# A change to a kernel

A Trainium2 kernel in raw Bass. Each change is traced through the code before it is run; then its result is given, and at the end why.

## The inputs

From the reference program:

~~~python
D_MODEL = 1024
BATCH = 1
SEQ = 1024
DEPTH = 1
CHUNK = 64
Q_BLOCK = 128
PLE_DIM = 256
DEEPNORM_ALPHA = (2 * DEPTH) ** 0.25
DEEPNORM_BETA = (8 * DEPTH) ** -0.25
LN_EPS = 1e-5
RMS_EPS = 1e-6
MIX_WIDTH = D_MODEL
HEAD_DIM = 64
POOL_WIDTH = MIX_WIDTH // 4
POOL_GROUPS = 4
POOL_GROUP_DIM = POOL_WIDTH // POOL_GROUPS
POOL_WINDOWS = (2, 4, 8, 16)
SSD_WIDTH = 3 * MIX_WIDTH // 8
SSD_HEADS = SSD_WIDTH // HEAD_DIM
SSD_GROUPS = 2
SSD_STATE = 128
SSD_CONV = 4
SSD_XBC_WIDTH = SSD_WIDTH + 2 * SSD_GROUPS * SSD_STATE
SB_WIDTH = MIX_WIDTH - POOL_WIDTH - SSD_WIDTH
SB_HEADS = SB_WIDTH // HEAD_DIM
COL_POOL = 0
COL_Z = COL_POOL + POOL_WIDTH
COL_XBC = COL_Z + SSD_WIDTH
COL_DT = COL_XBC + SSD_XBC_WIDTH
COL_Q = COL_DT + SSD_HEADS
COL_K = COL_Q + SB_WIDTH
COL_V = COL_K + SB_WIDTH
IN_COLS = COL_V + SB_WIDTH
D_FF = ((8 * D_MODEL // 3 + 255) // 256) * 256
FFN_CONV = 3
kernel_name = 'hybrid_pool_ssd_stickbreak_deepnorm_trunk'
_drawn_inputs = setup_inputs
def setup_inputs(seed: int = 0) -> dict:
    key = jax.random.key(seed)
    ks = jax.random.split(key, 26)
    def nrm(k, shape, scale):
        return jax.random.normal(k, shape, jnp.float32) * scale
    dt0 = jnp.exp(jax.random.uniform(ks[6], (DEPTH, SSD_HEADS), jnp.float32, np.log(1e-3), np.log(1e-1)))
    return {
        'x': nrm(ks[0], (BATCH, SEQ, D_MODEL), 1.0),
        'p': nrm(ks[1], (DEPTH, BATCH, SEQ, PLE_DIM), 1.0),
        'w_in': nrm(ks[2], (DEPTH, D_MODEL, IN_COLS), D_MODEL ** -0.5),
        'pool_w': nrm(ks[3], (DEPTH, POOL_GROUPS, POOL_GROUP_DIM, POOL_GROUP_DIM), POOL_GROUP_DIM ** -0.5),
        'pool_scale': 1.0 + nrm(ks[4], (DEPTH, POOL_WIDTH), 0.1),
        'ssd_conv_w': nrm(ks[5], (DEPTH, SSD_CONV, SSD_XBC_WIDTH), SSD_CONV ** -0.5),
        'ssd_conv_b': nrm(ks[7], (DEPTH, SSD_XBC_WIDTH), 0.01),
        'ssd_dt_bias': dt0 + jnp.log(-jnp.expm1(-dt0)),
        'ssd_a_log': jnp.log(jax.random.uniform(ks[8], (DEPTH, SSD_HEADS), jnp.float32, 1.0, 16.0)),
        'ssd_d': 1.0 + nrm(ks[9], (DEPTH, SSD_HEADS), 0.1),
        'ssd_norm_w': 1.0 + nrm(ks[10], (DEPTH, SSD_WIDTH), 0.05),
        'w_out': nrm(ks[11], (DEPTH, MIX_WIDTH, D_MODEL), MIX_WIDTH ** -0.5 * DEEPNORM_BETA),
        'ln1_g': 1.0 + nrm(ks[12], (DEPTH, D_MODEL), 0.05),
        'ln1_b': nrm(ks[13], (DEPTH, D_MODEL), 0.01),
        'ffn_w_up': nrm(ks[14], (DEPTH, D_MODEL, 2 * D_FF), D_MODEL ** -0.5),
        'ffn_conv_w': nrm(ks[15], (DEPTH, FFN_CONV, 2 * D_FF), FFN_CONV ** -0.5),
        'ffn_conv_b': nrm(ks[16], (DEPTH, 2 * D_FF), 0.01),
        'ffn_w_down': nrm(ks[17], (DEPTH, D_FF, D_MODEL), D_FF ** -0.5 * DEEPNORM_BETA),
        'ln2_g': 1.0 + nrm(ks[18], (DEPTH, D_MODEL), 0.05),
        'ln2_b': nrm(ks[19], (DEPTH, D_MODEL), 0.01),
        'ple_w_gate': nrm(ks[20], (DEPTH, D_MODEL, D_MODEL), D_MODEL ** -0.5),
        'ple_w_proj': nrm(ks[21], (DEPTH, PLE_DIM, D_MODEL), PLE_DIM ** -0.5 * DEEPNORM_BETA),
    }
def setup_inputs(seed=0):
    import zlib
    import numpy as np
    out = dict(_drawn_inputs(seed))
    spreads = {}
    factors = {'pool_scale': 2.836,
     'ssd_conv_b': 8.0,
     'ssd_d': 2.94,
     'ssd_norm_w': 3.986,
     'ln1_b': 5.434,
     'ffn_conv_b': 8.0,
     'ln2_b': 5.693}
    for name, (base, spread) in spreads.items():
        noise = np.random.default_rng([zlib.crc32(name.encode()), seed]).standard_normal(out[name].shape)
        drawn = base * np.exp(spread * noise) if base else spread * noise
        out[name] = __import__('jax').numpy.asarray(drawn.astype(out[name].dtype))
    for name, factor in factors.items():
        out[name] = (out[name] * factor).astype(out[name].dtype)
    return out
~~~

## The kernel

This version passes the check below. Parts that the changes do not touch are left out, as marked.

~~~python
from contextlib import ExitStack
import numpy as np
import concourse.bass as bass
from concourse import mybir
F32 = mybir.dt.float32
F32R = mybir.dt.float32r
I32 = mybir.dt.int32
SIGN = -2 ** 31
ALU = mybir.AluOpType
ACT = mybir.ActivationFunctionType
P = 128
D = 1024
S = 1024
HALF = 512
KT = D // P
MT = S // P
# ... lines 17 to 23 left out
FF_TILES = FF // P
PER_CHUNK = 2
CHUNKS = FF_TILES // PER_CHUNK
# ... lines 27 to 56 left out
RINGS = 3
RING_OF = {}
# ... lines 59 to 134 left out
for _s, _ps in enumerate(BY_STEP):
    for _it, _part, _parts in _ps:
        if _it[0] == "tile" and _it[2] == 0 and _part == 0:
            STARTS[IN_TILES.index(_it[1])] = _s
# ... lines 139 to 145 left out
for _name in H_TILES[:7]:
    CONV_AT.append(max([evacuated_at(("tile", _name)) + 1] + [t[-1] + GATE_LAG for t in TAPS_AT[-1:]]))
    TAPS_AT.append([s for s in range(CONV_AT[-1] + 1, NTICK) if s not in SPLIT_AT][:CONV - 1])
GATE_AT = [t[-1] + 1 for t in TAPS_AT]
for _name in H_TILES[7:10]:
# ... lines 151 to 157 stand in the diff
FULL = ([(o, 0) for o in OPERANDS] + [(d, 0) for d in (D0A, D1A, D0B, D1B)] + [(A22, 0)]
        + [(o, 1) for o in OPERANDS + (A22,)])
TAIL_OPS = ([(o, 0) for o in OPERANDS + (A22,)] + [(o, 1) for o in OPERANDS + (A22,)]
            + [(d, k) for k in range(2) for d in (D0A, D1A, D0B, D1B)])
PRODUCTS = {A11: 1, S1: 2, S2: 3, S3: 4, A12: 5, S4: 6, A22: 7}
LASTC = CHUNKS - 1
X_BANK, Y_BANK = (4, 2), (0, 6)
DOWN_BANKS, LAST_BANKS = (6, 7, 2, 3), (4, 5, 0, 1)
def ops(c):
    return TAIL_OPS if c == LASTC else FULL
def position(c, o, pp):
    return ops(c).index((o, pp))
def lo_count(c, o, pp):
    return len(FULL) * (c - 1) + position(c, o, pp) + 1
def product_count(c, o, pp):
    return 14 * (c - 1) + 7 * pp + PRODUCTS[o]
# ... lines 174 to 178 left out
TAIL = TASKS.index("rm0")
# ... lines 180 to 190 left out
def build(nc, ctx, a, out):
# ... lines 192 to 200 left out
    def sem(name):
        return ctx.enter_context(nc.semaphore(name))
# ... lines 203 to 212 left out
    st = put("ln_stats", [P, MT, 16])
# ... lines 214 to 224 left out
    def over(name, shape, first, dt=F32, of=0):
        assert first + (4 * int(np.prod(shape[1:])) + of * kb) / (4 * kb) <= 28, name
        return put(name, shape, dt, slot0 + (4 * first + of) * kb)
# ... lines 228 to 251 left out
    acc = over("acc", [P, KT, S], 0)
# ... lines 253 to 261 left out
    t1h, t1l = over("t1_hi", [P, 4, HALF], 21, F32R), over("t1_lo", [P, 4, HALF], 23, F32R)
    t2h, t2l = over("t2_hi", [P, 4, HALF], 11, F32R), over("t2_lo", [P, 4, HALF], 13, F32R)
    t4h, t4l = over("t4_hi", [P, 4, HALF], 15, F32R), over("t4_lo", [P, 4, HALF], 17, F32R)
    cf = over("conv_ff", [P, 2, S], 19)
    hh = [over("h_hi%d" % i, [P, S], (25, 26)[i], F32R) for i in range(2)]
# ... lines 267 to 272 stand in the diff
    lnb = over("ln2_bias", [P, D], 12)
    on = over("o_norm", [P, 4, D], 15)
    ps = ctx.enter_context(nc.psum_tensor("ps", [P, 8, HALF], F32))
    def two(i):
        return ps[:, 2 * i:2 * i + 2, :].rearrange("p b n -> p (b n)")
    def scores(hd):
        return two(1 + hd)
# ... lines 280 to 282 left out
    def table(name):
        return tab[:, TABLES.index(name), :]
# ... lines 285 to 320 left out
    y_norm, t_full, x1_done, x1_split = sem("y_norm"), sem("t_full"), sem("x1_done"), sem("x1_split")
    u_full, u_free, sig_done = sem("u_full"), sem("u_free"), sem("sig_done")
    t_made, t_hi, t_lo, n1_read = sem("t_made"), sem("t_hi"), sem("t_lo"), sem("n1_read")
    sum_done, op_hi_done, op_lo_done = sem("sum_done"), sem("op_hi_done"), sem("op_lo_done")
    prod_full, p1_done, combined = sem("prod_full"), sem("p1_done"), sem("combined")
# ... lines 326 to 334 stand in the diff
        eng.drain().then_inc(barrier, 1)
        eng.wait_ge(barrier, 4 * k)
    def wait_evacuated(eng, p):
        eng.wait_ge(p_free[p % 2], p // 2 + 1)
    def bank_of(p):
        return ps[:, p if p < 4 else p % 2, :]
    def unit_place(n, lo):
        kind, i = UNITS[n]
        if kind == "x":
            return (xl if lo else xh)[:, i, :]
        if kind == "out":
            return (ol if lo else oh)[i][:, :]
        if kind == "p":
            return (pl if lo else ph)[:, i, :]
        if kind == "proj":
            return (pwl if lo else pwh)[:, i, :]
        return (wl if lo else wh)[:, RING_OF[n] % RINGS, :]
# ... lines 352 to 369 left out
        nc.scalar.activation(unit_place(n, False), unit_raw(n), ACT.Copy).then_inc(hi_done, 1)
    def lo(n, eng=nc.vector):
        eng.wait_ge(hi_done, n + 1)
        eng.tensor_tensor(unit_place(n, True), unit_raw(n), unit_place(n, False).bitcast(F32),
                                ALU.subtract).then_inc(split_done, 1)
# ... lines 375 to 380 stand in the diff
        return {A11: raw[:, raw_a, 0:HALF], A12: raw[:, raw_a, HALF:D], A22: raw[:, raw_b, HALF:D],
                S1: t0[:, :], S3: t0[:, :], S2: t1, S4: t1,
                D0A: dn_raw[:, 0, :], D0B: dn_raw[:, 0, :], D1A: dn_raw[:, 1, :], D1B: dn_raw[:, 1, :]}[o]
    def wait_op_raw(eng, c, o, pp, it):
# ... lines 385 to 388 left out
            eng.wait_ge(raw_in[raw_b], 16 * (loads_before[raw_b] + pair + 1) + 32 * it)
        elif o in (S1, S2, S3, S4):
            eng.wait_ge(sum_done, 4 * pair + (S1, S2, S3, S4).index(o) + 1 + 8 * it)
        else:
# ... lines 393 to 398 stand in the diff
        b = c if q >= 0 else c - 1
        o_, pp_ = ops(b)[q]
        if o_ in PRODUCTS:
            eng.wait_ge(prod_full, product_count(b, o_, pp_) + 14 * it)
        else:
            eng.wait_ge(dn_full, 16 * (b - 1 + pp_) + (8 if o_ in (D0A, D1A) else 16) + 16 * it)
    def op_hi(c, o, pp, it=0):
        wait_op_raw(nc.scalar, c, o, pp, it)
        wait_op_place(nc.scalar, c, o, pp, it)
        nc.scalar.activation(op_place(c, o, pp, False), op_raw(o), ACT.Copy).then_inc(op_hi_done, 1)
    def op_lo(c, o, pp, it=0):
        nc.vector.wait_ge(op_hi_done, lo_count(c, o, pp) + 18 * it)
        nc.vector.tensor_tensor(op_place(c, o, pp, True), op_raw(o), op_place(c, o, pp, False).bitcast(F32),
                                ALU.subtract).then_inc(op_lo_done, 1)
    def up_row(pp, r):
        b = (Y_BANK if r else X_BANK)[pp]
        return ps[:, b:b + 2, :].rearrange("p b n -> p (b n)")
# ... lines 416 to 421 left out
    def _(eng):
# ... lines 423 to 451 left out
        def load_up(c, pp, r, it=0):
# ... lines 453 to 455 left out
        def load_down(c, o, it=0):
# ... lines 457 to 465 left out
        with eng.Fori(0, CHUNKS - 2) as it:
            eng.wait_ge(op_lo_done, lo_count(1, S4, 0) + 18 * it)
            load_up(1, 1, 0, it)
            eng.wait_ge(op_lo_done, lo_count(1, D1A, 0) + 18 * it)
            load_down(0, D0B, it)
            eng.wait_ge(op_lo_done, lo_count(1, D1B, 0) + 18 * it)
            load_down(1, D0A, it)
            eng.wait_ge(op_lo_done, lo_count(1, A22, 0) + 18 * it)
            load_up(1, 1, 1, it)
            eng.wait_ge(op_lo_done, lo_count(1, S4, 1) + 18 * it)
            load_up(2, 0, 0, it)
            eng.wait_ge(op_lo_done, lo_count(1, A22, 1) + 18 * it)
            load_up(2, 0, 1, it)
        eng.wait_ge(op_lo_done, lo_count(LASTC, S4, 0))
        load_up(LASTC, 1, 0)
        eng.wait_ge(op_lo_done, lo_count(LASTC, A22, 0))
        load_up(LASTC, 1, 1)
        eng.wait_ge(prod_full, product_count(LASTC, S2, 1))
        eng.dma_start(lng[:, :], a["ln2_g"].partition_broadcast(P)).then_inc(ln_in, 16)
        eng.dma_start(lnb[:, :], a["ln2_b"].partition_broadcast(P)).then_inc(ln_in, 16)
        eng.wait_ge(op_lo_done, lo_count(LASTC, D1A, 0))
        load_down(LASTC - 1, D0B)
        eng.wait_ge(op_lo_done, lo_count(LASTC, D1B, 0))
        load_down(LASTC, D0A)
# ... lines 490 to 499 stand in the diff
    @block.tensor
    def _(eng):
        mm = nc.tensor.matmul
        def three(dst, w_hi, w_lo, x_hi, x_lo, first, last):
            mm(dst, w_hi, x_hi, start=first, stop=False)
            mm(dst, w_hi, x_lo, start=False, stop=False)
            return mm(dst, w_lo, x_hi, start=False, stop=last)
        def piece(it, part, parts):
            kind, name, h, p = it
            bank = bank_of(p)
            if part == 0 and p >= 4:
                wait_evacuated(eng, p - 2 if p >= 6 else p - 4)
            if kind == "tile":
                i = IN_TILES.index(name)
# ... lines 514 to 517 left out
                for kt in range(part * KT // parts, (part + 1) * KT // parts):
                    c = slice(kt * P, (kt + 1) * P)
                    s_ = slice(h * HALF, (h + 1) * HALF)
                    if name == "dt":
                        mm(bank, wh[:, slot, c], xh[:, kt, s_], start=kt == 0, stop=False)
                        last = mm(bank, wh[:, slot, c], xl[:, kt, s_], start=False, stop=kt == KT - 1)
# ... lines 524 to 539 left out
        def z_scores(n):
# ... lines 541 to 547 left out
            s_, qc = g % 2, slice(b * P, (b + 1) * P)
# ... lines 549 to 576 left out
        def values(i):
            _, _, g, k, kb = BANK_TASKS[i]
            eng.wait_ge(wt_out, i + 1)
            first = kb == 2 * k + 1
# ... lines 581 to 585 left out
            for hd in range(2):
                c = slice(2 * hd * P + (P if first else 0), (2 * hd + 2) * P)
                last = mm(ps[:, 7, c], vn[g % 2][:, kb, :], un[:, c], start=first and hd == 0, stop=True,
                          skip_group_check=True)
            last.then_inc(av_done, 1)
        for kt in range(KT):
            eng.wait_ge(split_done, UNIT[("x", kt)] + 1)
            c = slice(kt * P, (kt + 1) * P)
            for kind, name, h, p in PROLOGUE[:4]:
                s_ = slice(h * HALF, (h + 1) * HALF)
# ... lines 596 to 600 left out
        for it in PROLOGUE[4:]:
# ... lines 602 to 628 left out
        def out_rows(m, kts):
# ... lines 630 to 634 left out
            for kt in kts:
# ... lines 636 to 638 left out
                elif kt < 5:
                    eng.wait_ge(ssd_split, (3, 2, 4).index(kt) + 1)
# ... lines 641 to 645 left out
        for name in TASKS:
# ... lines 647 to 671 left out
            dst = bank_pair(name)
# ... lines 673 to 703 left out
            elif kind == "po":
                for h in range(2):
                    s_ = slice(h * HALF, (h + 1) * HALF)
                    last = mm(dst[:, s_], pool_w[:, i, :], ht[:, 10 + i, s_], start=True, stop=True)
            elif kind == "rm":
                for j in range(3):
# ... lines 710 to 712 left out
                    for h in range(2):
                        s_ = slice(h * HALF, (h + 1) * HALF)
                        last = mm(dst[:, s_], table("rms_%d" % j), cv[:, 3 + j, s_], start=j == 0, stop=j == 2)
            elif kind == "sp":
                for h in range(2):
                    s_ = slice(h * HALF, (h + 1) * HALF)
# ... lines 719 to 728 left out
        def back(m):
# ... lines 730 to 732 left out
            dst = two(2 + m % 2)
# ... lines 734 to 741 left out
        def column_tile(dst, slot, n, halves):
            eng.wait_ge(split_done, n + 1)
            for h in halves:
                s_ = slice(h * HALF, (h + 1) * HALF)
# ... lines 746 to 755 left out
        def proj_item(j):
            dst = two(ple_item("proj", j) % 2)
            c = slice(j * P, (j + 1) * P)
            for h in range(2):
                s_ = slice(h * HALF, (h + 1) * HALF)
# ... lines 761 to 784 left out
        def first_up(t):
            n = FFN0 + t
            dst, slot = up_row(t // 2, t % 2), RING_OF[n] % RINGS
# ... lines 788 to 791 left out
            elif t == 3:
                column_tile(dst, slot, n, (1,)).then_inc(n1_read, 1)
            column_tile(dst, slot, n, (0,) if t == 3 else (0, 1)).then_inc(u_full, 1)
        def product(c, o, pp, it=0):
            first, second = slice(0, HALF), slice(HALF, S)
            x, y = X_BANK[pp], Y_BANK[pp]
            bank, t_h, t_l = {
                A11: (x, mh[:, 0:4, first], ml[:, 0:4, first]), S1: (x + 1, t1h, t1l), S2: (y + 1, t2h, t2l),
                S3: (y, mh[:, 0:4, second], ml[:, 0:4, second]), A12: (x, mh[:, 4:8, first], ml[:, 4:8, first]),
                S4: (x + 1, mh[:, 4:8, second], ml[:, 4:8, second]), A22: (y, t4h, t4l)}[o]
            w_h, w_l = op_place(c, o, pp, False), op_place(c, o, pp, True)
            fresh = o in (A11, S1, S2, S3)
            eng.wait_ge(op_lo_done, lo_count(c, o, pp) + 18 * it)
            for kt in range(4):
                k = slice(kt * P, (kt + 1) * P)
                dst = ps[:, bank, :]
                mm(dst, w_h[:, k], t_h[:, kt, :], start=fresh and kt == 0, stop=False, skip_group_check=True)
# ... lines 809 to 831 stand in the diff
            product(c, S1, 0, it)
            eng.wait_ge(row_done, 4 * (c - 1) + 2 + 4 * it)
            if c == 1:
                eng.wait_ge(t_lo, 12)
            product(c, S2, 0, it)
# ... lines 837 to 843 left out
        def even_last(c, it=0):
            eng.wait_ge(combined, 10 * (c - 1) + 3 + 10 * it)
            product(c, A22, 0, it)
        def odd(c, it=0):
            if c == LASTC:
                eng.wait_ge(row_done, 4 * (c - 1) + 3)
            else:
                eng.wait_ge(dn_added, 16 * (c - 1) + 15 + 16 * it)
            product(c, A11, 1, it)
            if c < LASTC:
                eng.wait_ge(dn_added, 16 * (c - 1) + 16 + 16 * it)
            product(c, S1, 1, it)
            if c == LASTC:
                eng.wait_ge(row_done, 4 * (c - 1) + 4)
            product(c, S2, 1, it)
# ... lines 859 to 862 left out
            product(c, S4, 1, it)
            eng.wait_ge(combined, 10 * (c - 1) + 8 + 10 * it)
            product(c, A22, 1, it)
        def chunk(c, it=0):
            even(c, it)
# ... lines 868 to 879 stand in the diff
                eng.wait_ge(o_nrm, m - 1)
            for kt in range(KT):
                last = turn(two((1, 3)[m % 2])[:, kt * P:(kt + 1) * P], acc[:, kt, m * P:(m + 1) * P])
            last.then_inc(o_full, 1)
        for t in range(4):
            first_up(t)
        chunk(1)
        with eng.Fori(0, CHUNKS - 4) as it:
            chunk(2, it)
        chunk(LASTC - 1)
        even(LASTC)
# ... lines 891 to 903 stand in the diff
        act = nc.scalar.activation
        def evacuate(it):
            kind, name, h, p = it
            if kind == "sums":
                return
            eng.wait_ge(p_full, p + 1)
            bank = bank_of(p)
            s_ = slice(h * HALF, (h + 1) * HALF)
            if kind == "turn":
                dst = dtt[:, s_] if name == 3 else vn[0][:, 4 * h:4 * h + 4, :].rearrange("p m n -> p (m n)")
                act(dst, bank, ACT.Copy).then_inc(p_free[p % 2], 1)
            elif name in H_TILES:
# ... lines 916 to 919 left out
                act(ht[:, H_TILES.index(name), s_], bank, ACT.Copy).then_inc(p_free[p % 2], 1)
            elif name in TURNED:
                g = TURNED.index(name)
                if name == "v2":
                    eng.wait_ge(av_done, TASKS_A_PAIR)
                dst = dtt if name == "dt" else vt[g % 2]
                act(dst[:, s_], bank, ACT.Copy).then_inc(p_free[p % 2], 1)
            else:
                g = int(name[1])
                act((qh if name[0] == "q" else kh)[g % 2][:, s_], bank, ACT.Copy).then_inc(qkv_hi, 1)
# ... lines 930 to 934 left out
        for it in PROLOGUE[:4]:
# ... lines 936 to 938 left out
        for it in PROLOGUE[4:]:
# ... lines 940 to 948 left out
        def outputs(g, k):
# ... lines 950 to 952 left out
            act(sb[HEAD:P, g, q], ps[HEAD:P, 7, 2 * P:4 * P], ACT.Copy).then_inc(o_out, 1)
        for n in range(NTICK + LAG):
# ... lines 955 to 960 left out
            if n in TASK_AT:
# ... lines 962 to 964 left out
                act(pair(un[:, :]), pair(ps[:, 6, :]), ACT.Copy).then_inc(wt_out, 1)
# ... lines 966 to 1006 left out
        def task(name):
            eng.wait_ge(d_full, TASKS.index(name) + 1)
# ... lines 1009 to 1017 left out
        def exponents(h):
            eng.wait_ge(arg_done, h + 1)
            if h >= 4:
                eng.wait_ge(d_full, TASKS.index("yy0") + 1)
            elif h >= 2:
                eng.wait_ge(sb_split, 3)
                eng.wait_ge(d_full, TASKS.index("st3") + 1)
# ... lines 1025 to 1042 left out
        eng.wait_ge(d_full, TASKS.index("yy1") + 1)
# ... lines 1044 to 1068 left out
        for m in range(MT):
# ... lines 1070 to 1072 left out
            act(st[:, m, 15:16], st[:, m, 14:15], ACT.Sqrt).then_inc(v_sqrt, 1)
# ... lines 1074 to 1082 left out
        for j in range(KT):
# ... lines 1084 to 1087 left out
            act(sig[:, j % 2, :], two(item % 2), ACT.Sigmoid).then_inc(sig_done, 1)
# ... lines 1089 to 1094 left out
        def tap(c, pp, r, it=0):
# ... lines 1096 to 1100 left out
            if 2 * c + pp:
                eng.wait_ge(h_done, 2 * c + pp + 2 * it)
# ... lines 1103 to 1105 left out
        def silu(c, pp, it=0):
            eng.wait_ge(row_done, 4 * c + 2 * pp + 1 + 4 * it)
            act(cf[:, 0, :], cf[:, 0, :], ACT.Silu).then_inc(silu_ff, 1)
        def h_high(c, pp, it=0):
            eng.wait_ge(glu_done, 2 * c + pp + 1 + 2 * it)
            if 0 < c < LASTC:
                eng.wait_ge(dn_full, 16 * c + 16 * it)
            elif c == LASTC:
                eng.wait_ge(prod_full, product_count(c, S1, 1))
            act((h2h if c == LASTC else hh)[pp][:, :], cf[:, 0, :], ACT.Copy).then_inc(hh_done, 1)
        def p1_copy(c, pp, it=0):
            eng.wait_ge(prod_full, product_count(c, A11, pp) + 14 * it)
# ... lines 1118 to 1121 left out
            act(pu[:, 0, :], ps[:, X_BANK[pp], :], ACT.Copy).then_inc(p1_done, 1)
# ... lines 1123 to 1147 left out
        def chunk(c, it=0):
# ... lines 1149 to 1179 left out
        with eng.Fori(0, CHUNKS - 4) as it:
            chunk(2, it)
        chunk(LASTC - 1)
        c = LASTC
# ... lines 1184 to 1187 left out
        op_hi(c, S2, 1)
# ... lines 1189 to 1195 left out
        h_high(c, 0)
        op_hi(c, D0A, 0)
        op_hi(c, D1A, 0)
        tap(c, 1, 0)
        op_hi(c, D0B, 0)
        op_hi(c, D1B, 0)
        silu(c, 1)
# ... lines 1203 to 1214 stand in the diff
            act(on[:, m % 4, :], two((1, 3)[m % 2]), ACT.Identity, scale=st[:, m, 13:14],
                bias=st[:, m, 12:13]).then_inc(o_nrm, 1)
    @block.vector
    def _(eng):
        v = nc.vector
        chained = [0]
        def link(ins):
            chained[0] += 1
            ins.then_inc(dve_chain, 1)
            eng.wait_ge(dve_chain, chained[0])
        def evacuate(it):
            kind, name, h, p = it
            if kind == "sums":
                eng.wait_ge(p_full, p + 1)
                v.tensor_copy(sm[:, 6:8, :], ps[:, p % 2, 0:128].rearrange("p (k n) -> p k n", k=2)[:, :, 0:DTN]
                              ).then_inc(p_free[p % 2], 1)
                wait_evacuated(eng, p)
                v.tensor_tensor(sm[:, 8, :], sm[:, 7, :], sm[:, 6, :], ALU.subtract).then_inc(decay_done, 1)
            elif kind == "turn" and name == 3:
                wait_evacuated(eng, p)
                f = slice(4 * h * SSD_HEADS, 4 * (h + 1) * SSD_HEADS)
# ... lines 1236 to 1241 left out
            elif kind == "tile" and name[0] in "qk":
                g, s_ = int(name[1]), slice(h * HALF, (h + 1) * HALF)
                eng.wait_ge(qkv_hi, HI_ORDER.index((kind, name, h)) + 1)
                hi_, lo_ = (qh, ql) if name[0] == "q" else (kh, kl)
                v.tensor_tensor(lo_[g % 2][:, s_], bank_of(p), hi_[g % 2][:, s_].bitcast(F32),
                                ALU.subtract).then_inc(p_free[p % 2], 1)
# ... lines 1248 to 1258 left out
        for it in PROLOGUE[:4]:
# ... lines 1260 to 1262 left out
        for it in PROLOGUE[4:]:
            evacuate(it)
        def remains(n, hd):
# ... lines 1266 to 1272 left out
            v.tensor_tensor(w, w, z[:, 1:keys], ALU.mult).then_inc(w_done, 1)
        for n in range(NTICK + LAG):
# ... lines 1275 to 1294 left out
            for j, at in enumerate(TAPS_AT):
                if n in at:
# ... lines 1297 to 1299 left out
                    ins = v.scalar_tensor_tensor(out=cv[:, j, b:], in0=ht[:, j, :S - b],
# ... lines 1301 to 1309 left out
            if n == DT_AT + 2:
# ... lines 1311 to 1313 left out
                v.scalar_tensor_tensor(out=sm[:, 5, :], in0=sm[:, 3, :], scalar=-1.0, in1=sm[:, 4, :],
                                       op0=ALU.mult, op1=ALU.mult).then_inc(dt_v, 1)
        meet(eng, 1)
        def task(name):
            eng.wait_ge(d_full, TASKS.index(name) + 1)
# ... lines 1319 to 1324 left out
        for k in range(4):
            src, free = task("xt%d" % k)
            for c in range(2):
                ch = 2 * k + c
                ins = v.tensor_tensor(heads(xdt[:, ch, :]), heads(src[:, c * HALF:c * HALF + SSD_W]),
                                      per_head(3, ch), ALU.mult)
                (ins.then_inc(free, 1) if c else ins.then_inc(xdt_done, 1))
        def argument(h):
# ... lines 1333 to 1335 left out
            for c in range(MT):
                t = slice(c * P, (c + 1) * P)
                ins = v.scalar_tensor_tensor(out=tmp[:, t], in0=src[:, t],
# ... lines 1339 to 1341 left out
        def decayed(h):
# ... lines 1343 to 1347 left out
            v.tensor_tensor(c_, c_, cv[:, 5 + g, :], ALU.mult).then_inc(wt_done, 1)
        def gated(i):
            src, free = task("yy%d" % i)
            eng.wait_ge(silu_done, 10)
            v.scalar_tensor_tensor(out=cv[:, i, :], in0=cv[:, i, :], scalar=param("ssd_d", i), in1=src,
                                   op0=ALU.mult, op1=ALU.add).then_inc(free, 1)
            evacuated("yy%d" % i)
            v.tensor_tensor(cv[:, i, :], cv[:, i, :], ht[:, 7 + i, :], ALU.mult).then_inc(hg_done, 1)
        for g in range(PAIRS):
            v.tensor_copy(mh[:, 5 + g, :], sb[:, g, :]).then_inc(mixh, 1)
        for k in range(4):
            src, free = task("st%d" % k)
            for c in range(2 if k < 3 else 1):
# ... lines 1361 to 1364 left out
                ins = v.tensor_tensor(hs[:, ch + 1, :], hs[:, ch + 1, :], src[:, c * HALF:c * HALF + SSD_W], ALU.add)
# ... lines 1366 to 1384 left out
        for k in range(2):
            src, free = task("po%d" % k)
            eng.wait_ge(mixh, 4 + k)
            v.scalar_tensor_tensor(out=ml[:, k, :], in0=src, scalar=param("pool_scale", k),
                                   in1=mh[:, k, :].bitcast(F32), op0=ALU.mult, op1=ALU.subtract).then_inc(free, 1)
# ... lines 1390 to 1392 left out
        def normalised(k):
            i = (1, 0, 2)[k]
            src = task("sp%d" % i)[0] if k else tmp[:, :]
            v.scalar_tensor_tensor(out=cv[:, i, :], in0=cv[:, i, :], scalar=param("norm_w", i), in1=src,
                                   op0=ALU.mult, op1=ALU.mult).then_inc(nrm_done, 1)
        def mix_lo(k):
            i = (1, 0, 2)[k]
            eng.wait_ge(mixh, 6 + k)
            v.tensor_tensor(ml[:, 2 + i, :], cv[:, i, :], mh[:, 2 + i, :].bitcast(F32),
                            ALU.subtract).then_inc(ssd_split, 1)
        lo(UNIT[("out", 0)])
        src, free = task("rm0")
        v.tensor_scalar(tmp[:, :], src, 1.0 / (SSD_W // 2), RMS_EPS, ALU.mult, ALU.add).then_inc(var_done, 1)
        lo(UNIT[("out", 1)])
        eng.wait_ge(sqrt_done, 1)
        for h in range(2):
            s_ = slice(h * HALF, (h + 1) * HALF)
            v.reciprocal(tmp[:, s_], tmp[:, s_]).then_inc(rms_done, 1)
# ... lines 1411 to 1421 left out
        def statistics(m, rows):
            v.bn_stats(st[:, m, 0:6], rows[:, 0:HALF])
            link(v.bn_stats(st[:, m, 6:12], rows[:, HALF:D]))
            link(v.bn_aggr(st[:, m, 12:14], st[:, m, 0:12]))
            return v.tensor_scalar(st[:, m, 14:15], st[:, m, 13:14], LN_EPS, None, ALU.add)
        def split_x1(m):
# ... lines 1428 to 1430 left out
            v.tensor_tensor(ml[:, :, t], acc[:, :, t], mh[:, :, t].bitcast(F32), ALU.subtract).then_inc(x1_split, 1)
        for m in range(MT):
# ... lines 1433 to 1438 left out
            v.scalar_tensor_tensor(out=yn[:, m % 2, :], in0=xn[:, :], scalar=ALPHA, in1=two(m % 2),
                                   op0=ALU.mult, op1=ALU.add).then_inc(y_read, 1)
            eng.wait_ge(y_read, m + 1)
            statistics(m, yn[:, m % 2, :]).then_inc(v_eps, 1)
# ... lines 1443 to 1446 left out
            v.tensor_scalar(yn[:, m % 2, :], yn[:, m % 2, :], st[:, m, 12:13], st[:, m, 15:16], ALU.subtract,
                            ALU.mult).then_inc(y_norm, 1)
# ... lines 1449 to 1456 left out
        for j in range(KT):
            item = ple_item("proj", j)
            eng.wait_ge(sig_done, j + 1)
            if j < 4:
                eng.wait_ge(t_hi, j + 1)
                v.tensor_tensor(t1l[:, j, :], t0[:, :], t1h[:, j, :].bitcast(F32), ALU.subtract).then_inc(t_lo, 1)
            eng.wait_ge(u_full, item + 1)
            v.tensor_tensor(sig[:, j % 2, :], sig[:, j % 2, :], two(item % 2), ALU.mult).then_inc(u_free, 1)
            eng.wait_ge(u_free, 2 * j + 1)
            eng.wait_ge(t_made, 4 * min(j + 1, 4))
            v.scalar_tensor_tensor(out=acc[:, j, :], in0=acc[:, j, :], scalar=ALPHA, in1=sig[:, j % 2, :],
                                   op0=ALU.mult, op1=ALU.add).then_inc(u_free, 1)
# ... lines 1469 to 1471 left out
        def taps(c, pp, r, it=0):
            t = 2 * pp + r
            src = up_row(pp, r)
            w = PARAMS["ff_w"] + 3 * (4 * c + t)
            eng.wait_ge(row_tap, 4 * c + t + 1 + 4 * it)
            v.scalar_tensor_tensor(out=cf[:, r, 1:], in0=src[:, :S - 1], scalar=column(w + 1, 12, it),
                                   in1=cf[:, r, 1:], op0=ALU.mult, op1=ALU.add).then_inc(row_mid, 1)
            eng.wait_ge(row_mid, 4 * c + t + 1 + 4 * it)
            v.scalar_tensor_tensor(out=cf[:, r, 2:], in0=src[:, :S - 2], scalar=column(w, 12, it),
                                   in1=cf[:, r, 2:], op0=ALU.mult, op1=ALU.add).then_inc(row_done, 1)
        def glu(c, pp, it=0):
            eng.wait_ge(silu_ff, 2 * c + pp + 1 + 2 * it)
            eng.wait_ge(row_done, 4 * c + 2 * pp + 2 + 4 * it)
            v.tensor_tensor(cf[:, 0, :], cf[:, 0, :], cf[:, 1, :], ALU.mult).then_inc(glu_done, 1)
        def h_low(c, pp, it=0):
            eng.wait_ge(hh_done, 2 * c + pp + 1 + 2 * it)
            h_h, h_l = (h2h, h2l) if c == LASTC else (hh, hl)
            v.tensor_tensor(h_l[pp][:, :], cf[:, 0, :], h_h[pp][:, :].bitcast(F32), ALU.subtract).then_inc(h_done, 1)
        def combine(c, pp, step, it=0):
# ... lines 1491 to 1493 left out
            product = {1: S2, 2: S1, 3: S3, 4: S4, 5: A22}[step]
            eng.wait_ge(prod_full, product_count(c, product, pp) + 14 * it)
            if step == 1:
                eng.wait_ge(p1_done, 2 * (c - 1) + pp + 1 + 2 * it)
                ins = v.tensor_tensor(u2, p1, ps[:, y + 1, :], ALU.add)
            elif step == 2:
                eng.wait_ge(combined, n + 1 + 10 * it)
                ins = v.tensor_tensor(p1, u2, ps[:, x + 1, :], ALU.add)
            elif step == 3:
                eng.wait_ge(combined, n + 2 + 10 * it)
                ins = v.tensor_tensor(ps[:, y + 1, :], p1, ps[:, y, :], ALU.add)
            elif step == 4:
                ins = v.tensor_tensor(ps[:, x + 1, :], u2, ps[:, x + 1, :], ALU.add)
# ... lines 1507 to 1524 stand in the diff
            eng.wait_ge(t_hi, 10 + 2 * i)
            v.tensor_tensor(t4l[:, 2 * i:2 * i + 2, :], sum_4[i][:, :, :], t4h[:, 2 * i:2 * i + 2, :].bitcast(F32),
                            ALU.subtract).then_inc(t_lo, 2)
        taps(0, 0, 0)
        lo(FFN0 + 3)
        taps(0, 0, 1)
        glu(0, 0)
        h_low(0, 0)
        taps(0, 1, 0)
# ... lines 1534 to 1536 left out
        v.tensor_tensor(ml[:, 0:4, HALF:S], sum_t[1][:, :, :], mh[:, 0:4, HALF:S].bitcast(F32),
                        ALU.subtract).then_inc(t_lo, 4)
        taps(0, 1, 1)
        op_lo(1, S2, 0)
# ... lines 1541 to 1544 left out
        op_lo(1, D0A, 0)
        op_lo(1, D1A, 0)
        h_low(0, 1)
        def chunk(c, it=0):
            combine(c, 0, 1, it)
            combine(c, 0, 2, it)
            op_lo(c, D0B, 0, it)
            combine(c, 0, 3, it)
            op_lo(c, D1B, 0, it)
# ... lines 1554 to 1565 stand in the diff
            op_lo(c, S4, 1, it)
            taps(c, 0, 1, it)
            op_lo(c, A22, 1, it)
            glu(c, 0, it)
            h_low(c, 0, it)
# ... lines 1571 to 1575 left out
            op_lo(c + 1, S2, 0, it)
# ... lines 1577 to 1579 left out
            taps(c, 1, 0, it)
            combine(c, 1, 5, it)
            op_lo(c + 1, S4, 0, it)
            taps(c, 1, 1, it)
            if c + 1 < LASTC:
                op_lo(c + 1, D0A, 0, it)
            glu(c, 1, it)
            if c + 1 < LASTC:
                op_lo(c + 1, D1A, 0, it)
# ... lines 1589 to 1601 left out
        taps(c, 0, 0)
        op_lo(c, S2, 1)
# ... lines 1604 to 1606 left out
        taps(c, 0, 1)
# ... lines 1608 to 1612 left out
        h_low(c, 0)
        op_lo(c, D0A, 0)
        combine(c, 1, 3)
        op_lo(c, D1A, 0)
        combine(c, 1, 4)
        taps(c, 1, 0)
# ... lines 1619 to 1656 stand in the diff
        chained = [0]
        def link(ins):
            chained[0] += 1
            ins.then_inc(pool_chain, 1)
            eng.wait_ge(pool_chain, chained[0])
        def doubled(dst, src, k, rows, done=None):
            link(g.tensor_copy(dst[rows, :k], src[rows, :k]))
            ins = g.tensor_tensor(dst[rows, k:], src[rows, k:], src[rows, :S - k], ALU.add)
            if done is None:
                link(ins)
            else:
                ins.then_inc(done, 1)
        for j in range(10):
            eng.wait_ge(gate_done, j + 1)
            x = cv[:, j, :] if j < 7 else ht[:, j, :]
            g.tensor_tensor(x, x, ht[:, min(j, 6), :], ALU.mult).then_inc(silu_done, 1)
# ... lines 1673 to 1676 left out
        for ch in range(MT):
# ... lines 1678 to 1682 left out
            g.tensor_tensor(heads(xw[:, ch, :]), heads(xdt[:, ch, :]), per_head(8, ch),
                            ALU.mult).then_inc(xw_done, 1)
        every, upper = slice(0, P), slice(HEAD, P)
        def mean_and_rest(i):
            eng.wait_ge(pool_scaled, i + 1)
            link(g.tensor_tensor(pb[:, 0:16], pb[:, 0:16], table("pool_cnt")[:, 16 * i:16 * i + 16], ALU.mult))
            g.tensor_tensor(ht[:, 10 + i, :], pb[:, :], ht[:, 10 + i, :], ALU.subtract).then_inc(pooled, 1)
# ... lines 1690 to 1693 left out
        for k in range(PAIRS):
            eng.wait_ge(mixh, k + 1)
            g.tensor_tensor(ml[:, 5 + k, :], sb[:, k, :], mh[:, 5 + k, :].bitcast(F32),
                            ALU.subtract).then_inc(sb_split, 1)
# ... lines 1698 to 1707 left out
        for j in range(4):
            if j:
                eng.wait_ge(t_lo, j)
            g.tensor_tensor(t0[:, :], acc[:, j, hi_half], acc[:, j, lo_half], ALU.subtract).then_inc(t_made, 1)
            eng.wait_ge(t_made, 4 * j + 1)
            g.tensor_tensor(sum_t[0][:, j, :], acc[:, 4 + j, hi_half], t0[:, :], ALU.subtract).then_inc(t_made, 1)
            g.tensor_tensor(sum_t[1][:, j, :], acc[:, 4 + j, hi_half], acc[:, j, hi_half],
                            ALU.subtract).then_inc(t_made, 1)
            eng.wait_ge(t_made, 4 * j + 3)
            g.tensor_tensor(sum_4[j // 2][:, j % 2, :], acc[:, 4 + j, lo_half], sum_t[0][:, j, :],
                            ALU.subtract).then_inc(t_made, 1)
        def weight_sums(c, pp, it=0):
# ... lines 1720 to 1723 left out
            if n:
                eng.wait_ge(op_lo_done, lo_count(c if pp else c - 1, S3, 1 - pp) + 18 * it)
            g.tensor_tensor(t0[:, :], wb[:, 0:HALF], wb[:, HALF:D], ALU.add).then_inc(sum_done, 1)
            if n:
                eng.wait_ge(op_lo_done, lo_count(c if pp else c - 1, S4, 1 - pp) + 18 * it)
            eng.wait_ge(sum_done, n + 1 + 8 * it)
            g.tensor_tensor(t1, t0[:, :], wa[:, 0:HALF], ALU.subtract).then_inc(sum_done, 1)
            eng.wait_ge(op_lo_done, lo_count(c, S1, pp) + 18 * it)
            eng.wait_ge(sum_done, n + 2 + 8 * it)
            g.tensor_tensor(t0[:, :], wa[:, 0:HALF], wb[:, 0:HALF], ALU.subtract).then_inc(sum_done, 1)
            eng.wait_ge(op_lo_done, lo_count(c, S2, pp) + 18 * it)
            g.tensor_tensor(t1, wa[:, HALF:D], t1, ALU.subtract).then_inc(sum_done, 1)
        for pp in range(2):
            weight_sums(1, pp)
        with eng.Fori(0, CHUNKS - 3) as it:
            for pp in range(2):
                weight_sums(2, pp, it)
# ... lines 1741 to 1752 stand in the diff
    return w.reshape(KT, P, n, P).transpose(2, 1, 0, 3).reshape(n, P, D)
def _tables():
    i, j = np.arange(P)[:, None], np.arange(P)[None, :]
    one = lambda c: np.broadcast_to(c, (P, P)).astype(np.float32)
    cnt = np.ones((P, P), np.float32)
# ... lines 1758 to 1814 left out
~~~

## The check

Each version is built for the chip and then run in the instruction-level simulator with its race detector on. The run must end, and the outputs must be finite and agree with the reference within bounds. A version can fail by a data race, a semaphore race, a deadlock, NaN or inf, wrong values, a read of memory that it has not written, or a refusal by the build. The simulator fills memory that was never written with NaN and refuses most reads of bytes that still belong to an earlier tile.

## Change 1, to the kernel above

~~~diff
--- before.py
+++ after.py
@@ -151,7 +151,7 @@
     GATE_AT.append(max(evacuated_at(("tile", _name)) + 1, GATE_AT[-1] + 2))
 DT_AT = evacuated_at(("turn", 3)) + 1
 SUMS_AT = 2 + next(s for s, d in enumerate(DONE_AT) if any(it[0] == "sums" for it in d))
-GAIN_ON_VECTOR = (3, 5, 6, 7)
+QUARTER = 2 * P
 A11, S1, S2, S3, A12, S4, A22 = "a11", "s1", "s2", "s3", "a12", "s4", "a22"
 OPERANDS = (A11, S1, S2, S3, A12, S4)
 D0A, D1A, D0B, D1B = "d0a", "d1a", "d0b", "d1b"
@@ -267,6 +267,8 @@
     hl = [over("h_lo%d" % i, [P, S], (27, 10)[i], F32R) for i in range(2)]
     h2h = [over("last_h_hi%d" % i, [P, S], (21, 23)[i], F32R) for i in range(2)]
     h2l = [over("last_h_lo%d" % i, [P, S], (22, 24)[i], F32R) for i in range(2)]
+    last_h = over("last_w_hi", [P, 2, HALF], 13, F32R)
+    last_l = over("last_w_lo", [P, 2, HALF], 14, F32R)
     pu = over("partial", [P, 2, HALF], 8)
     dn_raw = over("down_raw", [P, 2, HALF], 9)
     lng = over("ln2_gain", [P, D], 11)
@@ -326,9 +328,8 @@
     row_tap, row_mid, row_done = sem("row_tap"), sem("row_mid"), sem("row_done")
     silu_ff, glu_done, hh_done, h_done = sem("silu_ff"), sem("glu_done"), sem("hh_done"), sem("h_done")
     dn_in, dn_full, dn_added = sem("dn_in"), sem("dn_full"), sem("dn_added")
-    ln_in, o_full, o_eps, o_sqrt, o_aff, o_nrm, o_gain, o_bias = (
-        sem("ln_in"), sem("o_full"), sem("o_eps"), sem("o_sqrt"), sem("o_aff"), sem("o_nrm"), sem("o_gain"),
-        sem("o_bias"))
+    ln_in, o_full, o_eps, o_sqrt, o_aff, o_nrm, o_bias = (
+        sem("ln_in"), sem("o_full"), sem("o_eps"), sem("o_sqrt"), sem("o_aff"), sem("o_nrm"), sem("o_bias"))
     o_last = sem("o_last")
     stored = [sem("stored%d" % i) for i in range(4)]
     def meet(eng, k):
@@ -375,6 +376,8 @@
     raw_a, raw_b = (FFN0 + 4) % RAWS, (FFN0 + 5) % RAWS
     loads_before = [sum(1 for n, u in enumerate(UNITS) if u[0] != "x" and n % RAWS == r) for r in range(RAWS)]
     def op_place(c, o, pp, lo):
+        if c == LASTC and pp and o in (D0B, D1B):
+            return (last_l if lo else last_h)[:, (D0B, D1B).index(o), :]
         s_ = (position(c, o, pp) + 4) % 6
         return (wl if lo else wh)[:, s_ // 2, s_ % 2 * HALF:(s_ % 2 + 1) * HALF]
     def op_raw(o):
@@ -393,6 +396,9 @@
             eng.wait_ge(dn_in, 64 * (c - 1 + pp) + (32 if o in (D0A, D1A) else 64) + 64 * it)
     def wait_op_place(eng, c, o, pp, it):
         q = position(c, o, pp) - 6
+        if c == LASTC and pp and o in (D0B, D1B):
+            eng.wait_ge(prod_full, product_count(c, S2, 1))
+            return
         if c == 1 and q < 0:
             eng.wait_ge(u_full, 2 * KT + {0: 3, 1: 3, 2: 4, 3: 4, 4: 2, 5: 2}[q + 6])
             return
@@ -490,10 +496,10 @@
         eng.wait_ge(op_lo_done, lo_count(LASTC, D1A, 1))
         load_down(LASTC, D0B)
         for m in range(MT):
-            if m < MT - 1:
+            if m < MT - 2:
                 eng.wait_ge(o_bias, m + 1)
             else:
-                eng.wait_ge(o_last, 1)
+                eng.wait_ge(o_last, m - MT + 3)
             eng.dma_start(out[m * P:(m + 1) * P, :], on[:, m % 4, :]).then_inc(stored[m % 4], 16)
         for i in range(4):
             eng.wait_ge(stored[i], 16 * MT // 4)
@@ -809,23 +815,34 @@
                 mm(dst, w_h[:, k], t_l[:, kt, :], start=False, stop=False, skip_group_check=True)
                 last = mm(dst, w_l[:, k], t_h[:, kt, :], start=False, stop=kt == 3, skip_group_check=True)
             last.then_inc(prod_full, 1)
-        def down(c, k, pp, it=0):
-            j, h = (k // 2, k % 2) if pp == 0 else (k % 8, k // 8)
+        def down(c, k, it=0):
+            j, h = k // 2, k % 2
             s_, jc = slice(h * HALF, (h + 1) * HALF), slice(j % 4 * P, (j % 4 + 1) * P)
             if k == 0:
-                eng.wait_ge(h_done, 2 * (c + pp) + 2 * it)
-            if (pp == 0 and k % 8 == 0) or (pp == 1 and k in (0, 4)):
-                eng.wait_ge(op_lo_done, lo_count(c, D1A if j < 4 else D1B, pp) + 18 * it)
-            first = 16 * (c - 1 + pp)
-            if k >= 4 or pp:
-                eng.wait_ge(dn_added, first + k - 3 + 16 * it)
-            bank = (LAST_BANKS if c == LASTC else DOWN_BANKS)[k % 4]
-            h_h, h_l = (h2h, h2l) if pp else (hh, hl)
+                eng.wait_ge(h_done, 2 * c + 2 * it)
+            if k % 8 == 0:
+                eng.wait_ge(op_lo_done, lo_count(c, D1A if j < 4 else D1B, 0) + 18 * it)
+            if k >= 4:
+                eng.wait_ge(dn_added, 16 * (c - 1) + k - 3 + 16 * it)
             for i in range(2):
                 o = ((D0A, D1A), (D0B, D1B))[j // 4][i]
-                last = three(ps[:, bank, :], op_place(c, o, pp, False)[:, jc], op_place(c, o, pp, True)[:, jc],
-                             h_h[i][:, s_], h_l[i][:, s_], i == 0, i == 1)
+                last = three(ps[:, DOWN_BANKS[k % 4], :], op_place(c, o, 0, False)[:, jc], op_place(c, o, 0, True)[:, jc],
+                             hh[i][:, s_], hl[i][:, s_], i == 0, i == 1)
             last.then_inc(dn_full, 1)
+        def last_down(q, jp, k):
+            pp, i = divmod(k, 2)
+            h_h, h_l = (h2h, h2l) if pp else (hh, hl)
+            s_ = slice(q * QUARTER, (q + 1) * QUARTER)
+            for j in (2 * jp, 2 * jp + 1):
+                o = ((D0A, D1A), (D0B, D1B))[j // 4][i]
+                w_h, w_l = op_place(LASTC, o, pp, False), op_place(LASTC, o, pp, True)
+                jc = slice(j % 4 * P, (j % 4 + 1) * P)
+                dst = ps[:, LAST_BANKS[jp], j % 2 * QUARTER:(j % 2 + 1) * QUARTER]
+                mm(dst, w_h[:, jc], h_h[i][:, s_], start=k == 0 and j % 2 == 0, stop=False, skip_group_check=True)
+                mm(dst, w_h[:, jc], h_l[i][:, s_], start=False, stop=False, skip_group_check=True)
+                last = mm(dst, w_l[:, jc], h_h[i][:, s_], start=False, stop=k == 3, skip_group_check=True)
+            if k == 3:
+                last.then_inc(dn_full, 1)
         def even(c, it=0):
             eng.wait_ge(row_done, 4 * (c - 1) + 1 + 4 * it)
             product(c, A11, 0, it)
@@ -868,12 +885,12 @@
             for k in range(16):
                 if k == 0:
                     eng.wait_ge(row_done, 4 * (c - 1) + 4 + 4 * it)
-                down(c, k, 0, it)
+                down(c, k, it)
             even_last(c, it)
             odd(c, it)
         def turn_back(m):
-            if m in (0, MT // 2):
-                eng.wait_ge(dn_added, 16 * (CHUNKS - 1) + 8 + 8 * (m // 4))
+            if m % 2 == 0:
+                eng.wait_ge(dn_added, 16 * (LASTC - 1) + 4 * (m // 2 + 1))
             if m == 0:
                 eng.wait_ge(row_done, 4 * CHUNKS)
             elif m >= 2:
@@ -891,13 +908,28 @@
         even_last(LASTC)
         odd(LASTC)
         eng.wait_ge(row_done, 4 * LASTC + 2)
-        for k in range(16):
-            down(LASTC, k, 0)
-        for k in range(16):
-            if k in (9, 10, 12, 13):
-                turn_back((9, 10, 12, 13).index(k))
-            down(LASTC, k, 1)
-        for m in range(MT // 2, MT):
+        eng.wait_ge(h_done, 2 * LASTC)
+        for jp in range(4):
+            if jp in (0, 2):
+                eng.wait_ge(op_lo_done, lo_count(LASTC, D1B if jp else D1A, 0))
+            last_down(0, jp, 0)
+            last_down(0, jp, 1)
+        eng.wait_ge(h_done, 2 * LASTC + 1)
+        for jp in range(4):
+            if jp in (0, 2):
+                eng.wait_ge(op_lo_done, lo_count(LASTC, D1B if jp else D1A, 1))
+            last_down(0, jp, 2)
+        eng.wait_ge(h_done, 2 * LASTC + 2)
+        for jp in range(4):
+            last_down(0, jp, 3)
+        for q in range(1, 4):
+            for jp in range(4):
+                eng.wait_ge(dn_added, 16 * (LASTC - 1) + 4 * (q - 1) + jp + 1)
+                for k in range(4):
+                    last_down(q, jp, k)
+                if jp in (0, 2):
+                    turn_back(2 * q - 2 + jp // 2)
+        for m in range(MT - 2, MT):
             turn_back(m)
     @block.scalar
     def _(eng):
@@ -1203,12 +1235,14 @@
         tap(c, 1, 1)
         op_hi(c, D0A, 1)
         op_hi(c, D1A, 1)
-        h_high(c, 1)
         op_hi(c, D0B, 1)
         op_hi(c, D1B, 1)
+        h_high(c, 1)
         for m in range(MT):
             eng.wait_ge(o_eps, m + 1)
             act(st[:, m, 15:16], st[:, m, 14:15], ACT.Sqrt).then_inc(o_sqrt, 1)
+            if m >= MT - 2:
+                continue
             eng.wait_ge(o_aff, m + 1)
             if m >= 4:
                 eng.wait_ge(stored[m % 4], 16 * (m // 4))
@@ -1507,18 +1541,26 @@
             else:
                 ins = v.tensor_tensor(ps[:, y, :], u2, ps[:, y, :], ALU.add)
             ins.then_inc(combined, 1)
-        def add_down(c, pp, ks, it=0):
-            first = 16 * (c - 1 + pp)
+        def add_down(c, ks, it=0):
+            first = 16 * (c - 1)
             for k in ks:
-                j, h = (k // 2, k % 2) if pp == 0 else (k % 8, k // 8)
+                j, h = k // 2, k % 2
                 eng.wait_ge(dn_full, first + k + 1 + 16 * it)
                 dst = acc[:, j, h * HALF:(h + 1) * HALF]
                 if k == 0:
                     eng.wait_ge(u_free, 2 * KT)
                     if first:
                         eng.wait_ge(dn_added, first + 16 * it)
-                bank = (LAST_BANKS if c == LASTC else DOWN_BANKS)[k % 4]
-                v.tensor_tensor(dst, dst, ps[:, bank, :], ALU.add).then_inc(dn_added, 1)
+                v.tensor_tensor(dst, dst, ps[:, DOWN_BANKS[k % 4], :], ALU.add).then_inc(dn_added, 1)
+        def add_last(q, jps):
+            for jp in jps:
+                n = 16 * (LASTC - 1) + 4 * q + jp
+                eng.wait_ge(dn_full, n + 1)
+                if q == 0 and jp == 0:
+                    eng.wait_ge(dn_added, n)
+                dst = acc[:, 2 * jp:2 * jp + 2, q * QUARTER:(q + 1) * QUARTER]
+                v.tensor_tensor(dst, dst, ps[:, LAST_BANKS[jp], :].rearrange("p (j n) -> p j n", j=2),
+                                ALU.add).then_inc(dn_added, 1)
         eng.wait_ge(t_hi, 8)
         v.tensor_tensor(t2l[:, :, :], sum_t[0][:, :, :], t2h[:, :, :].bitcast(F32), ALU.subtract).then_inc(t_lo, 4)
         for i in range(2):
@@ -1554,12 +1596,12 @@
             op_lo(c, A22, 0, it)
             combine(c, 0, 4, it)
             taps(c, 0, 0, it)
-            add_down(c, 0, range(5), it)
+            add_down(c, range(5), it)
             op_lo(c, A11, 1, it)
-            add_down(c, 0, range(5, 8), it)
+            add_down(c, range(5, 8), it)
             op_lo(c, S1, 1, it)
             op_lo(c, S2, 1, it)
-            add_down(c, 0, range(8, 16), it)
+            add_down(c, range(8, 16), it)
             op_lo(c, S3, 1, it)
             op_lo(c, A12, 1, it)
             combine(c, 0, 5, it)
@@ -1619,38 +1661,46 @@
         op_lo(c, D0B, 0)
         op_lo(c, D1B, 0)
         combine(c, 1, 5)
-        add_down(c, 0, range(0, 2))
-        taps(c, 1, 1)
         op_lo(c, D0A, 1)
         op_lo(c, D1A, 1)
-        add_down(c, 0, range(2, 6))
+        taps(c, 1, 1)
         glu(c, 1)
-        add_down(c, 0, range(6, 9))
-        h_low(c, 1)
-        add_down(c, 0, range(9, 11))
         op_lo(c, D0B, 1)
         op_lo(c, D1B, 1)
-        add_down(c, 0, range(11, 16))
-        add_down(c, 1, range(9))
+        h_low(c, 1)
+        add_last(0, range(4))
         eng.wait_ge(ln_in, 32)
-        def gain(m):
-            eng.wait_ge(o_nrm, m + 1)
-            v.tensor_tensor(on[:, m % 4, :], on[:, m % 4, :], lng[:, :], ALU.mult).then_inc(o_gain, 1)
-        for m in range(MT):
-            eng.wait_ge(o_full, m + 1)
-            statistics(m, two((1, 3)[m % 2])).then_inc(o_eps, 1)
-            if m < 4:
-                add_down(c, 1, ((9,), (10, 11), (12, 13), (14, 15))[m])
-            if m - 1 in GAIN_ON_VECTOR:
-                gain(m - 1)
+        def rows(m):
+            return two((1, 3)[m % 2])
+        def affine(m):
             eng.wait_ge(o_sqrt, m + 1)
             link(v.reciprocal(st[:, m, 13:14], st[:, m, 15:16]))
-            v.scalar_tensor_tensor(out=st[:, m, 12:13], in0=st[:, m, 12:13], scalar=-1.0, in1=st[:, m, 13:14],
-                                   op0=ALU.mult, op1=ALU.mult).then_inc(o_aff, 1)
-        m = MT - 1
-        gain(m)
-        eng.wait_ge(o_gain, len(GAIN_ON_VECTOR))
-        v.tensor_tensor(on[:, m % 4, :], on[:, m % 4, :], lnb[:, :], ALU.add).then_inc(o_last, 1)
+            v.tensor_scalar(st[:, m, 12:13], st[:, m, 12:13], st[:, m, 13:14], -1.0, ALU.mult,
+                            ALU.mult).then_inc(o_aff, 1)
+        for q in range(1, 4):
+            m = 2 * q - 2
+            add_last(q, (0,))
+            eng.wait_ge(o_full, m + 1)
+            statistics(m, rows(m)).then_inc(o_eps, 1)
+            add_last(q, (1,))
+            affine(m)
+            add_last(q, (2,))
+            eng.wait_ge(o_full, m + 2)
+            statistics(m + 1, rows(m + 1)).then_inc(o_eps, 1)
+            add_last(q, (3,))
+            affine(m + 1)
+        for m in range(MT - 2, MT):
+            eng.wait_ge(o_full, m + 1)
+            statistics(m, rows(m)).then_inc(o_eps, 1)
+            eng.wait_ge(stored[m % 4], 16)
+            y = on[:, m % 4, :]
+            v.scalar_tensor_tensor(out=y, in0=rows(m), scalar=st[:, m, 12:13], in1=lng[:, :], op0=ALU.subtract,
+                                   op1=ALU.mult).then_inc(o_nrm, 1)
+            eng.wait_ge(o_sqrt, m + 1)
+            link(v.reciprocal(st[:, m, 13:14], st[:, m, 15:16]))
+            eng.wait_ge(o_nrm, m + 1)
+            v.scalar_tensor_tensor(out=y, in0=y, scalar=st[:, m, 13:14], in1=lnb[:, :], op0=ALU.mult,
+                                   op1=ALU.add).then_inc(o_last, 1)
     @block.gpsimd
     def _(eng):
         g = nc.gpsimd
@@ -1741,12 +1791,9 @@
         for pp in range(2):
             weight_sums(LASTC, pp)
         eng.wait_ge(ln_in, 32)
-        for m in range(MT - 1):
-            if m in GAIN_ON_VECTOR:
-                eng.wait_ge(o_gain, GAIN_ON_VECTOR.index(m) + 1)
-            else:
-                eng.wait_ge(o_nrm, m + 1)
-                link(g.tensor_tensor(on[:, m % 4, :], on[:, m % 4, :], lng[:, :], ALU.mult))
+        for m in range(MT - 2):
+            eng.wait_ge(o_nrm, m + 1)
+            link(g.tensor_tensor(on[:, m % 4, :], on[:, m % 4, :], lng[:, :], ALU.mult))
             g.tensor_tensor(on[:, m % 4, :], on[:, m % 4, :], lnb[:, :], ALU.add).then_inc(o_bias, 1)
 def _tiles(w):
     n = w.shape[1] // P
~~~

### Trace

1. The hunks, in order.
- `GAIN_ON_VECTOR` gives way to `QUARTER` = 256.
- New `last_h` (slot 13) and `last_l` (slot 14), [P, 2, 512] float32r, 4 KiB each.
- `o_gain` is removed.
- `op_place` sends D0B/D1B of (LASTC, pp 1) to `last_h`/`last_l`.
- `wait_op_place` waits for `product_count(c, S2, 1)` for those two.
- Stores of tiles 6 and 7 wait on `o_last` 1 and 2.
- `down` loses `pp`; `last_down` fills `LAST_BANKS` (4, 5, 0, 1) by token quarter.
- `turn_back` waits on `dn_added` at even m; new TensorE tail.
- ScalarE moves `h_high(c, 1)` later and skips the normalisation of tiles 6 and 7.
- `add_down` loses `pp`; `add_last` is new; new VectorE tail.
- GpSimd does gain and bias for tiles 0 to 5.

2. Counts. Let L = LASTC and B = 16(L−1). The chunks before L give B increments of `dn_full` and `dn_added`. `last_down` increments once per (q, jp), to B+4q+jp+1, which is the `n + 1` of `add_last`. For q = 1, jp = 0 the refill of bank 4 waits for B+1, the add of (0, 0); for q = 3, jp = 3 it waits for B+12, the add of (2, 3). `turn_back` at m = 0, 2, 4, 6 waits for B+4, B+8, B+12, B+16, the full quarter holding tiles m and m+1. The counts agree.

3. Slots 13 and 14. Do they hold live data? `t2l` [P, 4, 512] covers 13 and 14; `lnb` is 12 and `on` starts at 15. The last reader of `t2l` is product S2 of (L, 1), and `wait_op_place` waits for exactly that count. `op_lo` follows through `op_hi_done`. Reads in `last_down` k = 2 follow `lo_count(LASTC, D1B, 1)` at jp = 2, the first jp with j ≥ 4. Each name is written before it is read.

4. Ring places. `TAIL_OPS` positions: D0A0 14, D1A0 15, D0B0 16, D1B0 17, D0A1 18, D1A1 19. With (position+4) % 6 these are 0 to 5, all distinct, so all eight down operands live together. D0A1 has q = 12, (S4, 1); D1A1 has q = 13, (A22, 1). Both are products, so no `dn_full` wait remains that the smaller total of B+16 could starve.

5. Order of `op_lo_done`. VectorE still issues D0B0, D1B0, D0A1, D1A1, D0B1, D1B1, matching positions 16 to 21. The sync queue loads D0B after `lo_count(LASTC, D1A, 1)`, which now comes before `taps(c, 1, 1)`. ScalarE issues `tap(c, 1, 1)`, then four `op_hi`, then `h_high(c, 1)`. VectorE blocks at `op_lo(c, D0A, 1)` until ScalarE passes `tap(c, 1, 1)`. Its printed wait is `h_done` ≥ 2L+1, met by `h_low(c, 0)`; its other waits are left out, and `combine(c, 1, 5)` is issued before the block. `glu(c, 1)` precedes `op_lo(c, D0B, 1)`, and `h_high(c, 1)` needs only `glu_done`. No cycle forms here.

6. Accumulation bits. Each bank holds two groups, columns 0:256 and 256:512. `start=k == 0 and j % 2 == 0` is set only on the first matmul in the bank. The Trainium skill, "PSUM — Partial Sum Buffer", states that this clears the bits of the whole bank, that the second group then overwrites on its first write, and warns that the columns must be disjoint. They are. Later k add onto set bits.

7. First use of banks 4, 5, 0, 1 for q = 0. Banks 4, 5 are `up_row(0, 0)` and banks 0, 1 are `up_row(0, 1)`. Their last readers are `taps(L, 0, 0)` and `taps(L, 0, 1)`, ending at `row_done` 4L+1 and 4L+2. TensorE keeps `eng.wait_ge(row_done, 4 * LASTC + 2)`. The pp = 1 rows live in banks 2, 3, 6, 7, untouched until `turn_back(0)` waits for `row_done` 4·CHUNKS. `h_done` 2L, 2L+1, 2L+2 cover `hh/hl`, `h2[0]` and `h2[1]`. That closes the inputs.

8. `turn_back` banks. Even m writes `two(1)`, banks 2, 3; odd m writes `two(3)`, banks 6, 7; neither meets `LAST_BANKS`. Reuse waits on `o_nrm` ≥ m−1, the read of tile m−2 by ScalarE. That read follows `o_aff`, hence VectorE's statistics. For m = 6, 7 the waits are 5 and 6, ScalarE's increments for tiles 4 and 5. `turn_back` reads `acc` quarter q−1 while `add_last` writes quarter q: other columns.

9. Tail progress. TensorE: (1,0), turn 0, (1,1), (1,2), turn 1, (1,3), (2,0), turn 2. VectorE: add (1,0), statistics 0, add (1,1), affine 0, add (1,2), statistics 1, add (1,3), affine 1. Turn 2 needs B+8 and `o_nrm` 1, both reachable, since affine 0 needs only (1,1). In q = 3, turn 5 needs `o_nrm` 4, after affine 3 at the end of q = 2. Tiles 4 and 5 wait for `stored` 16 from tiles 0 and 1, which depend on GpSimd only. The run can end.

10. Does `o_nrm` have two unordered writers? ScalarE gives 1 to 6, VectorE gives 7 and 8. VectorE's first increment follows `o_full` 7, so `turn_back(6)`, which waits only for `o_nrm` ≥ 5. This does not yet order it after ScalarE's sixth increment. But before that increment VectorE issues `statistics(6)`, then waits for `stored[2]`, then the instruction; the `o_sqrt` wait comes only afterwards. ScalarE's act of tile 5 needs `o_aff` 6 and `stored[1]` 16. So the test is whether anything else holds VectorE: `o_full` counts turn 6 as 7, and turn 7 is not needed. `stored[2]` ≥ 16 implies `o_bias` 3, so only `o_nrm` 3. No printed line puts ScalarE's tile-5 increment before VectorE's tile-6 increment.

11. Consequence. Three waits ask for `o_nrm` ≥ 6: `turn_back(7)` and GpSimd at m = 5 directly, and ≥ 7 on VectorE through it. If VectorE's increment for tile 6 lands first, the count reaches 6 while ScalarE may still read banks 6, 7 and write `on[:, 1, :]`. `turn_back(7)` would overwrite those banks and GpSimd would read an unfinished tile. In time ScalarE probably finishes first, as affine 5 precedes turn 6 and the statistics of tile 6, but timing is no order. The value 6 can be met by either increment. The wait at 7 is sound, needing both.

12. Remaining places. `st` chains are linked: the mean comes from a linked `bn_aggr`; the reciprocal follows `o_sqrt`, which follows `o_eps`. `affine` uses one pointer scalar and an immediate. The new `scalar_tensor_tensor` has one PSUM input. (x − mean)·gain·rstd + bias equals the layer norm. `on` slots 2, 3 wait for their stores. `o_last` has one writer. The first `add_last` waits for `dn_added` ≥ B.

13. Weighing. Space, accumulation, values and progress close. The open fault is `o_nrm`, incremented from two engines with no order between the sixth and seventh increments. The missing order holds on every schedule; the data race on banks 6, 7 and `on` follows from it only when VectorE overtakes. A pass is possible if the detector credits the waits at 6 to ScalarE's increment alone. The forecast is a semaphore race on `o_nrm`.

Verdict before the run: it fails with a semaphore race (chance of passing: 30 in 100).

### Result

The version failed with a semaphore race.

~~~text
SemaphoreRace: DVE (I-8525) increments semaphore 194:o_nrm from 6 to 7 and is not ordered after PE (I-5589)'s wait for it >= 6, which can be met by Activation (I-6917) (incremented it to 6) and also by this update: on hardware the wait may pass after either.
~~~

## Trying a fix

Steps 10 and 11 found it: the DVE update from 6 to 7 is tile 6's, the PE wait for 6 is `turn_back(7)`, and Activation's sixth is tile 5's. Only VectorE needs its two increments, so they belong on `dve_chain`, leaving `o_nrm` to ScalarE.

~~~diff
--- before.py
+++ after.py
@@ -1695,9 +1695,8 @@
             eng.wait_ge(stored[m % 4], 16)
             y = on[:, m % 4, :]
-            v.scalar_tensor_tensor(out=y, in0=rows(m), scalar=st[:, m, 12:13], in1=lng[:, :], op0=ALU.subtract,
-                                   op1=ALU.mult).then_inc(o_nrm, 1)
+            link(v.scalar_tensor_tensor(out=y, in0=rows(m), scalar=st[:, m, 12:13], in1=lng[:, :], op0=ALU.subtract,
+                                        op1=ALU.mult))
             eng.wait_ge(o_sqrt, m + 1)
             link(v.reciprocal(st[:, m, 13:14], st[:, m, 15:16]))
-            eng.wait_ge(o_nrm, m + 1)
             v.scalar_tensor_tensor(out=y, in0=y, scalar=st[:, m, 13:14], in1=lnb[:, :], op0=ALU.mult,
                                    op1=ALU.add).then_inc(o_last, 1)
~~~

`o_nrm` now ends at 6 with one writer. `turn_back(7)` and GpSimd at m = 5 ask for at most 6, so no wait starves. `link` orders the gain result before the last instruction, and its wait adds no cross-engine dependency. The risk left is a second fault in the new tail that this message hid, in a wait or place among the left-out lines; the printed counts and slots close, so a pass is likely. Chance of passing: 86 in 100.

The patched version passed the check.

The run confirms that no race or other fault shows with `o_nrm` incremented by ScalarE alone; the patched version was not run on a chip. The patch cures the fault, GpSimd's wait at m = 5 included, and keeps the change whole. It gives up a little: `link` makes VectorE wait for the gain instruction before it goes on to the `o_sqrt` wait and the reciprocal.

## Why change 1 failed

The rule: an increment that a wait did not count, but that can also meet it in place of one that it counted, is safe only when it is ordered after the wait, or after the increments that the wait counted. The message applies it to a wait that either engine's update can meet, and VectorE's update for tile 6 is ordered after neither. Before the change ScalarE alone incremented `o_nrm`, in its own order, so every count named one tile.

On a chip (not run), if VectorE overtakes, TensorE writes banks ScalarE is reading; the Trainium skill, "PSUM — Partial Sum Buffer", states that this raises a collision error with wrong data.

The trace in hindsight. Steps 10 and 11 decided it: `turn_back(6)` needs only `o_nrm` 5 and `stored[2]` only 3, so the value 6 has two possible sources. Step 8 had given the wait for 6 in `turn_back(7)` to ScalarE's increment for tile 5 alone, which is false; steps 10 and 11 put that right.

Step 11 is right in "The wait at 7 is sound, needing both": VectorE issues its tile-7 increment only after that wait, so 7 needs all six ScalarE increments and its own for tile 6. Its "Three waits ask for `o_nrm` ≥ 6" is a miscount: two waits ask for 6, and VectorE asks for 7 and then for 8. Its "affine 5 precedes turn 6" is false as an order: `turn_back(6)` waits for `dn_added` B+16, which `add_last(3, (3,))` gives before `affine(5)` is issued, and for `o_nrm` 5, which is tile 4's. Only the statistics of tile 6 come after affine 5, in VectorE's own order.

Step 5 rested on left-out waits of `tap`. It is false in "`h_high(c, 1)` needs only `glu_done`": at c == LASTC the function also waits on `prod_full` for `product_count(c, S1, 1)`, which `h_high(c, 0)` has already passed, so no cycle follows. The message settles step 13's doubt: the detector does not credit the wait to ScalarE alone. GpSimd's wait at m = 5, the second exposure named, stays in the patched version, where only ScalarE's increments can meet it.

To carry over. When a change moves the last trips of a stage to another engine and keeps the stage's counting semaphore, list every wait on that semaphore and check that each value can be reached only by the increments it means; the boundary value between the two engines is the first to test, not the only one.
